# A change to a kernel

A Trainium2 kernel in raw Bass. Each change is traced through the code before it is run; then its result is given, and at the end why.

## The inputs

From the reference program:

~~~python
D_MODEL = 1024
BATCH = 1
SEQ = 512
DEPTH = 2
HEAD_DIM = 64
N_HEADS = D_MODEL // HEAD_DIM
N_MIXERS = 4
GROUP_HEADS = N_HEADS // N_MIXERS
GROUP_WIDTH = GROUP_HEADS * HEAD_DIM
D_FF = 4 * D_MODEL
NORM_EPS = 1e-6
Q_BLOCK = 128
NEG_INF = -1e30
FORCE = 1e30
TINY = 1e-30
N_BUCKETS = 32
MAX_DISTANCE = 128
N_BIAS_HEADS = 3 * GROUP_HEADS
MOBA_BLOCK = 256
MOBA_TOPK = 3
MOBA_Q_CHUNK = 64
NSA_KV_DIM = HEAD_DIM
CMP_LEN = 32
CMP_STRIDE = 16
CMP_HIDDEN = 256
SLC_LEN = 64
SLC_TOPN = 4
WINDOW = 512
DIFF_HALF = HEAD_DIM // 2
SPLIT_SIZES = ((GROUP_WIDTH,) * 3
               + (GROUP_WIDTH,) * 3
               + (GROUP_WIDTH,)
               + (NSA_KV_DIM,) * 6
               + (3 * GROUP_HEADS,)
               + (GROUP_WIDTH,) * 3)
D_IN = sum(SPLIT_SIZES)
D_FF_2 = 2816
D_POOL = 256
POOL_WINDOWS = (2, 4, 8, 16)
POOL_GROUP = D_POOL // len(POOL_WINDOWS)
D_CONV = 256
CONV_WIDTH = 3
NA_HEADS = 8
NA_HEAD_DIM = 64
D_NA = NA_HEADS * NA_HEAD_DIM
def setup_inputs(seed=0):
    out = dict(first_inputs(seed))
    for name, value in second_inputs(seed + 1).items():
        if name != "x":
            out[name + "_2"] = value
    return out
def setup_inputs(seed=0):
    import zlib
    import numpy as np
    out = dict(_drawn_inputs(seed))
    spreads = {}
    factors = {'cmp_pos_k': 23.094,
     'cmp_pos_v': 3.044,
     'diff_lambda': 15.2,
     'pool_scale_2': 3.249,
     'rpb_2': 64.0}
    for name, (base, spread) in spreads.items():
        noise = np.random.default_rng([zlib.crc32(name.encode()), seed]).standard_normal(out[name].shape)
        drawn = base * np.exp(spread * noise) if base else spread * noise
        out[name] = jnp.asarray(drawn.astype(out[name].dtype))
    for name, factor in factors.items():
        out[name] = (out[name] * factor).astype(out[name].dtype)
    return out
~~~

## The kernel

This version passes the check below. Parts that the changes do not touch are left out, as marked.

~~~python
import math
from contextlib import ExitStack
import numpy as np
import concourse.bass as bass
from concourse import mybir
ALU = mybir.AluOpType
ACT = mybir.ActivationFunctionType
AX = mybir.AxisListType
F32 = mybir.dt.float32
F32R = mybir.dt.float32r
P = 128
DEPTH = 2
SEQ = 512
D_MODEL = 1024
NT = SEQ // P
NC = D_MODEL // P
HEAD = 64
HEADS = 4
GROUP = HEADS * HEAD
PAIRS = HEADS // 2
D_FF = 4 * D_MODEL
D_FF2 = 2816
NORM_EPS = 1e-6
LN_EPS = 1e-5
TINY = 1e-30
NEG = -1e30
N_BUCKETS, MAX_DISTANCE = 32, 128
CMP_LEN, CMP_STRIDE, CMP_HIDDEN = 32, 16, 256
N_CMP = (SEQ - CMP_LEN) // CMP_STRIDE + 1
CMP_PAD = 32
SLC_LEN, SLC_TOPN = 64, 4
N_SLC = SEQ // SLC_LEN
DIFF_HALF = HEAD // 2
ALPHA = (2.0 * DEPTH) ** 0.25
POOL_WINDOWS = (2, 4, 8, 16)
GRID_W = 64
GRID_H = SEQ // GRID_W
NA_HEADS, NA_PAIRS = 8, 4
NA_COLS = 16
RPB_W = 2 * NA_COLS - 1
RPB_H = 2 * GRID_H - 1
RPB_PAD = 32
RPB_SIZE = NA_HEADS * GRID_H * RPB_W + 2 * RPB_PAD
NA_TILES = ((0, 2), (0, 3), (1, 3), (2, 2))
NA_KEYS = [n * P for _, n in NA_TILES]
NA_REACH = 3 * NA_COLS
NA_EDGE = 2 * NA_COLS
NA_BIAS = GRID_H * (NA_REACH + 2 * NA_EDGE)
assert GRID_W == NT * NA_COLS and NA_COLS * GRID_H == P
PART = 8
# ... lines 51 to 53 left out
SLOTS = 4
BLOCKS_AT = 12 * SEQ
PIECE = NC * P
R_ATT, R_CMP, R_OUT = 2, 2, NC // SLOTS
R_UP, R_DOWN = PART // SLOTS, NC // SLOTS
ROUND_SB, ROUND_MB, ROUND_DF, ROUND_CMP = 0, R_ATT, 2 * R_ATT, 3 * R_ATT
ROUND_OUT = ROUND_CMP + R_CMP
ROUND_MLP = ROUND_OUT + R_OUT
R_PART1 = R_UP + R_DOWN
ROUNDS1 = ROUND_MLP + PARTS1 * R_PART1
R_GU = [2 * n // SLOTS for n in PARTS2]
ROUNDS_FFN = sum(R_GU) + len(PARTS2) * R_DOWN
ROUND_PROJ = ROUNDS_FFN
ROUND_NA = ROUND_PROJ + 1
# ... lines 68 to 71 left out
GP_SETUP = NC // 2
GP_OUT = 3 * R_ATT * 2
GP_MLP = GP_OUT + NC // 2
GP_PART1 = (PART + NC) // 2
GPS1 = GP_MLP + PARTS1 * GP_PART1
GP_FFN = sum(PARTS2) + len(PARTS2) * NC // 2
GP_PROJ = GP_FFN
GP_NA = GP_PROJ + 2
# ... lines 80 to 87 left out
ST_FINAL = 1 + DEPTH * STAGES1
# ... lines 89 to 91 left out
ST_END = ST_B2 + DEPTH * STAGES2
T5_LOADS = 3 * PAIRS
LAG = 3
STATS = 8
U = 2 * NT
MAPS_MB, MAPS_DF, MAPS_NS = 0, 2 * U, 6 * U
MAPS1 = 10 * U
NORM_MB, NORM_NS = 0, 2 * U
NORMS1 = 6 * U
TR_SB, TR_MB, TR_DF, TR_NS = 0, 2 * U, 4 * U, 6 * U
TRS1 = 10 * U
def columns(**widths):
    at, out = 0, {}
    for name, w in widths.items():
        out[name] = (at, at + w)
        at += w
    return out, at
CONST, CONST_W = columns(ident=P, ones=P, neg_rows=12, head_ones=P, strict=SEQ, cover=N_SLC, past=NT * N_SLC,
# ... lines 110 to 113 left out
def emit(nc, x_in, weights, const_in, bucket_in, par1_in, par2_in, table_in, rpb_in, out):
    with ExitStack() as ctx:
        def sb(name, shape, dtype=F32):
            return ctx.enter_context(nc.sbuf_tensor(name, shape, dtype))
        def sem(name):
            return ctx.enter_context(nc.semaphore(name))
        bias_scratch = nc.dram_tensor("bias_scratch", (12, P, SEQ + P), F32, kind="Internal").ap()
# ... lines 121 to 127 left out
        const = sb("const", [P, CONST_W])
        par1 = sb("par1", [P, PAR1_W])
        par2 = sb("par2", [P, PAR2_W])
        with ExitStack() as hidden_ctx:
            hidH = hidden_ctx.enter_context(nc.sbuf_tensor("hidH", [P, PART, SEQ], F32R))
            hidL = hidden_ctx.enter_context(nc.sbuf_tensor("hidL", [P, PART, SEQ], F32R))
        with ExitStack() as blocks_ctx:
            blocks_ctx.enter_context(nc.sbuf_tensor("below_blocks", [P, BLOCKS_AT], F32))
            blkH = blocks_ctx.enter_context(nc.sbuf_tensor("blkH", [P, CMP_LEN + 1, HEAD], F32R))
            blkL = blocks_ctx.enter_context(nc.sbuf_tensor("blkL", [P, CMP_LEN + 1, HEAD], F32R))
# ... lines 138 to 140 left out
        def c(name):
            return const[:, CONST[name][0]:CONST[name][1]]
        def p1(name):
            return par1[:, PAR1[name][0]:PAR1[name][1]]
        def p2(name):
            return par2[:, PAR2[name][0]:PAR2[name][1]]
        ident, ones = c("ident"), c("ones")
        space = big[:, :].rearrange("p (f s) -> p f s", s=SEQ)
        place = [0]
        def cut(n):
            place[0] += n
            assert place[0] <= 32 * SEQ
            return big[:, place[0] - n:place[0]]
# ... lines 154 to 175 left out
        def flat2(a):
            return a[:, :, :].rearrange("p t d -> p (t d)")
# ... lines 178 to 180 left out
        def sb_unit(bufs, hh, t):
            at = P * t * (t + 1) // 2
            return bufs[hh][:, at:at + (t + 1) * P]
# ... lines 184 to 194 left out
        def bit(n):
            place2[0] += n
            assert place2[0] <= 1024
            return small[:, place2[0] - n:place2[0]]
# ... lines 199 to 220 left out
        def bank(name):
            return ctx.enter_context(nc.psum_tensor(name, [P, SEQ], F32))
        acc = [bank("acc0"), bank("acc1")]
        scp = [bank("score0"), bank("score1")]
        trp = [bank("trans0"), bank("trans1")]
        outp, spare = bank("outp"), bank("spare")
        w_loaded = [sem(f"w_loaded{s}") for s in range(SLOTS)]
        pieces_done = sem("pieces_done")
        evacuated = [sem("evacuated0"), sem("evacuated1")]
        const_rest = sem("const_rest")
        const_loaded, x_loaded, table_loaded = sem("const_loaded"), sem("x_loaded"), sem("table_loaded")
        par_loaded, rpb_loaded = sem("par_loaded"), sem("rpb_loaded")
# ... lines 233 to 258 left out
            sem("ns_turned"), sem("blocks_ready"), sem("hid_copied"), sem("hid_sq"),
            sem("hid_poly"), sem("hid_exp"), sem("gelu_ready"))
        cmp_kv, cmp_copied, cmp_scores, cmp_shift, cmp_exp, pc_ready, pc_turned, pc_copied, imp_ready = (
            sem("cmp_kv"), sem("cmp_copied"), sem("cmp_scores"), sem("cmp_shift"), sem("cmp_exp"),
            sem("pc_ready"), sem("pc_turned"), sem("pc_copied"), sem("imp_ready"))
        gate_exp = sem("gate_exp")
        silu_ready = sem("silu_ready")
        pooled, pool_mm = sem("pooled"), sem("pool_mm")
        out_turned, out_copied = sem("out_turned"), sem("out_copied")
        def big_pad(n, wide):
            return prob[:, :, :].rearrange("p b s -> p (b s)")[:, n * wide:(n + 1) * wide]
        block = ctx.enter_context(nc.Block())
        def settle(eng, *waits):
            waits = [(s, eng.compute_val(value)) for s, value in waits]
            eng.wait_ge(const_loaded, 16)
            for s, value in waits:
                eng.wait_ge(s, value)
        def begin(eng, stage):
            settle(eng, *[(end, stage) for end in (pe_end, act_end, dve_end, pool_end)])
        def finish(eng, end):
            eng.drain().then_inc(end, 1)
        @block.sync
        def _(sp):
            first = CONST["neg_rows"][1]
            sp.dma_start(const[:, 0:first], const_in[:, 0:first]).then_inc(const_loaded, 16)
            sp.dma_start(space[:, 0:2 * NT, :].rearrange("p (t h) s -> p t (h s)", t=NT),
                         x_in.rearrange("(t p) d -> p t d", p=P)).then_inc(x_loaded, 16)
            def piece(offset, width, slot, split):
                if split is not None:
                    sp.wait_ge(split_done, split)
                sp.dma_start(wraw[:, slot, 0:width], bass.AP(weights.tensor, offset, [[width, P], [1, width]])
                             ).then_inc(w_loaded[slot], 16)
            size = P * PIECE
            for s in range(SLOTS):
                piece(s * size, PIECE, s, None)
            sp.dma_start(const[:, first:], const_in[:, first:]).then_inc(const_rest, 16)
            with sp.Fori(1, DEPTH * ROUNDS1) as r:
                for s in range(SLOTS):
                    piece(r * (SLOTS * size) + s * size, PIECE, s, r * SLOTS + s - SLOTS + 1)
            ffn = []
            for n, r_gu in zip(PARTS2, R_GU):
                ffn += [(r_gu, PIECE), (R_DOWN, n * P)]
            runs = ffn + [(1 + NA_PAIRS + R_OUT, PIECE)] + ffn
            layer_size = sum(k * SLOTS * P * w for k, w in runs)
            with sp.Fori(0, DEPTH) as layer:
                at, rounds = DEPTH * ROUNDS1 * SLOTS * size, ROUND_B2
                for k, w in runs:
                    with sp.Fori(0, k) as r:
                        for s in range(SLOTS):
                            piece(layer * layer_size + r * (SLOTS * P * w) + (at + s * P * w), w, s,
                                  layer * (ROUNDS2 * SLOTS) + r * SLOTS + ((rounds - 1) * SLOTS + s + 1))
                    at += k * SLOTS * P * w
                    rounds += k
            for s in range(SLOTS):
                last = DEPTH * (ROUNDS1 * SLOTS * size + layer_size)
                piece(last + s * size, PIECE, s, (ROUND_B2 + DEPTH * ROUNDS2 - 1) * SLOTS + s + 1)
        @block.tensor
        def _(pe):
            def product(slot, rnd, accum, n=NC, hi=opH, lo=opL, ready=None):
                pe.wait_ge(split_done, rnd * SLOTS + slot + 1)
                for k in range(n):
                    if ready is not None:
                        pe.wait_ge(*ready(k))
                    w = slice(k * P, (k + 1) * P)
                    pe.matmul(accum[:, :], wH[:, slot, w], hi[:, k, :], start=k == 0, stop=False)
                    pe.matmul(accum[:, :], wH[:, slot, w], lo[:, k, :], start=False, stop=False)
                    mm = pe.matmul(accum[:, :], wL[:, slot, w], hi[:, k, :], start=False, stop=k == n - 1)
                mm.then_inc(pieces_done, 1)
            def group(j, rnd, gp, n=NC, hi=opH, lo=opL, ready=None):
                pe.wait_ge(evacuated[j % 2], gp + j // 2)
                product(j, rnd, acc[j % 2], n, hi, lo, ready)
            def four(rnd, gp, n=NC, hi=opH, lo=opL, ready=None):
                for j in range(SLOTS):
                    group(j, rnd, gp, n, hi, lo, ready if j == 0 else None)
            def down(rounds, gps, hids, n):
                for r in range(R_DOWN):
                    four(r + rounds, r * 2 + gps, n, hidH, hidL,
                         (lambda k: (hid_ready, hids + k + 1)) if r == 0 else None)
            def op_ready(n):
                return lambda k: ((op_lo, op_lo_pool)[k % 2], n * (NC // 2) + (k // 2 + 1))
            def norm(n):
                settle(pe, (stat_ready, n + 1))
                pe.matmul(scp[0][:, :], ones, stat, start=True, stop=True).then_inc(summed, 1)
                finish(pe, pe_end)
            def layer_norm(n):
                settle(pe, (ln_stat_ready, n + 1))
                pe.matmul(scp[0][:, :], ones, stat, start=True, stop=True).then_inc(ln_summed, 1)
                for k in range(NC):
                    pe.wait_ge(ln_squared, n * NC + k + 1)
                    mm = pe.matmul(scp[1][:, :], ones, squares[:, k, :], start=k == 0, stop=k == NC - 1)
                mm.then_inc(ln_var, 1)
                finish(pe, pe_end)
            def project(it, rnd, gp, ready=None):
                group(0, rnd, gp, ready=ready)
                group(1, rnd, gp)
                pe.wait_ge(qk_ready, it + 1)
                def rest():
                    pe.wait_ge(v_ready, it + 1)
                    for t in range(NT):
                        mm = pe.transpose(spare[:, t * P:(t + 1) * P], vT[:, t * P:(t + 1) * P], ident)
                    mm.then_inc(v_turned, 1)
                    group(3, rnd, gp)
                    pe.wait_ge(v_copied, it + 1)
                return {1: lambda: group(2, rnd, gp), 2: rest}
            def turn_probs(m, width, tb):
                if m >= 2:
                    pe.wait_ge(pt_ready, tb + m - 1)
                for j in range(width // P):
                    mm = pe.transpose(trp[m % 2][:, j * P:(j + 1) * P], m_prob[0][:, j * P:(j + 1) * P], ident)
                mm.then_inc(transposed, 1)
            m_prob = [None]
            def apply_values(m, tb, hh, t, width, values, first=True, last=True, extra=None):
                pe.wait_ge(pt_ready, tb + m + 1)
                o = outp[HEAD * hh:HEAD * (hh + 1), t * P:(t + 1) * P]
                if extra is not None:
                    pe.matmul(o, extra[0], extra[1], start=True, stop=False)
                n = width // P
                for j in range(n):
                    mm = pe.matmul(o, values(j), probT[:, m % 2, j * P:(j + 1) * P],
                                   start=first and extra is None and j == 0, stop=last and j == n - 1)
                mm.then_inc(pv_done, 1)
            def softmax_maps(mb, nb, tb, maps, after={}):
                n = len(maps)
                for i in range(n + LAG + 1):
                    if i < n:
                        q, k, width = maps[i][:3]
                        if i >= 2:
                            pe.wait_ge(biased, mb + i - 1)
                        pe.matmul(scp[i % 2][:, 0:width], q, k, start=True, stop=True).then_inc(scores_ready, 1)
                    turned, applied = i - LAG, i - LAG - 1
                    if 0 <= turned < n:
                        pe.wait_ge(normed, nb + turned + 1)
                        m_prob[0] = prob[:, turned % 4, :]
                        turn_probs(turned, maps[turned][2], tb)
                    if applied >= 0:
                        _, _, width, args = maps[applied]
                        apply_values(applied, tb, width=width, **args)
                    if i in after:
                        after[i]()
            def half_of(a, hh):
                return a[HEAD * hh:HEAD * (hh + 1)]
            def q_tile(hh, t):
                return half_of(qT, hh)[:, t * P:(t + 1) * P]
            def v_head(hh):
                return lambda j: v_nat[:, j, HEAD * hh:HEAD * (hh + 1)]
            def stick_breaking(layer, pair):
                it = layer * 6 + pair
                after = project(it, layer * ROUNDS1 + pair + ROUND_SB, layer * GPS1 + pair * 2 + GP_SETUP,
                                op_ready(layer * SPLITS1))
                ub, tb = layer * (2 * U) + pair * U, layer * TRS1 + pair * U + TR_SB
                units = [(hh, t) for hh in range(2) for t in range(NT)]
                for i, (hh, t) in enumerate(units):
                    if i >= 2:
                        pe.wait_ge(sb_z, ub + i - 1)
                    pe.matmul(scp[i % 2][:, 0:(t + 1) * P], q_tile(hh, t), half_of(kT, hh)[:, 0:(t + 1) * P],
                              start=True, stop=True).then_inc(sb_scores, 1)
                for step in (1, 2):
                    after[step]()
                for i in range(U + 1):
                    if i < U:
                        hh, t = units[i]
                        if t == 0:
                            pe.wait_ge(sb_prob, layer * 4 + pair * 2 + hh + 1)
                        m_prob[0] = sb_unit(sb_t, hh, t)
                        turn_probs(i, (t + 1) * P, tb)
                    if i >= 1:
                        hh, t = units[i - 1]
                        apply_values(i - 1, tb, hh, t, (t + 1) * P, v_head(hh))
                finish(pe, pe_end)
            def moba(layer, pair):
                it = layer * 6 + pair + 2
                after = project(it, layer * ROUNDS1 + pair + ROUND_MB,
                                layer * GPS1 + pair * 2 + (GP_SETUP + 2 * R_ATT))
                softmax_maps(layer * MAPS1 + pair * U + MAPS_MB, layer * NORMS1 + pair * U + NORM_MB,
                             layer * TRS1 + pair * U + TR_MB,
                             [(q_tile(hh, t), half_of(kT, hh)[:, 0:(t + 1) * P], (t + 1) * P,
                               dict(hh=hh, t=t, values=v_head(hh))) for hh in range(2) for t in range(NT)], after)
                finish(pe, pe_end)
            def differential(layer, pair):
# ... lines 438 to 444 left out
                for i in range(U + LAG + 1):
                    if i < U:
                        hh, t = units[i]
                        for half in range(2):
# ... lines 449 to 452 left out
                            pe.matmul(scp[half][:, 0:(t + 1) * P], qT[at:at + DIFF_HALF, t * P:(t + 1) * P],
                                      kT[at:at + DIFF_HALF, 0:(t + 1) * P], start=True, stop=True
                                      ).then_inc(scores_ready, 1)
                    turned, applied = i - LAG, i - LAG - 1
# ... lines 457 to 465 left out
                pe.wait_ge(df_sq, layer * PAIRS + pair + 1)
                pe.matmul(spare[:, :], c("head_ones"), score[:, 0, :], start=True, stop=True).then_inc(df_sum, 1)
                finish(pe, pe_end)
            def nsa_select(layer):
                rnd = layer * ROUNDS1 + ROUND_CMP
                for i, to in ((1, acc[0]), (2, acc[1]), (3, spare)):
                    for t in range(NT):
                        mm = pe.transpose(to[:, t * P:(t + 1) * P], side[:, i, t * P:(t + 1) * P], ident)
                    mm.then_inc(ns_turned, 1)
                pe.wait_ge(blocks_ready, layer + 1)
# ... lines 476 to 489 left out
                settle(pe, (hid_out, layer + 1))
                for h in range(2):
                    mm = pe.transpose(scp[1][:, h * HEAD:(h + 1) * HEAD], rows[0:HEAD, 1, h * P:(h + 1) * P],
                                      ident[0:HEAD, 0:HEAD])
                mm.then_inc(hid_turned, 1)
                pe.wait_ge(gelu_ready, layer * 2 + 2)
                for half in range(2):
                    for h in range(2):
                        pe.matmul(half_of(scp[0], half)[:, 0:N_CMP], p1("w2k")[:, h * HEAD:(h + 1) * HEAD],
                                  gx[:, h, 0:N_CMP], start=h == 0, stop=h == 1)
                for h in range(2):
                    mm = pe.matmul(scp[1][:, 0:HEAD], h1v[:, h, :, :].rearrange("p a b -> p (a b)"),
                                   p1("w2v")[:, h * HEAD:(h + 1) * HEAD], start=h == 0, stop=h == 1)
                mm.then_inc(cmp_kv, 1)
                pe.wait_ge(cmp_copied, layer + 1)
                for t in range(NT):
                    for pair in range(PAIRS):
                        at = (t * PAIRS + pair) * 2 * CMP_PAD
                        mm = pe.matmul(trp[0][:, at:at + 2 * CMP_PAD], side[:, 4 + pair, t * P:(t + 1) * P],
                                       kc_diag[:, :], start=True, stop=True)
                mm.then_inc(cmp_scores, 1)
                for n, src, to in ((0, pc, trp[1]), (1, pcg, trp[0])):
                    pe.wait_ge(pc_ready, layer * 2 + n + 1)
                    for t in range(NT):
                        mm = pe.transpose(to[:, t * P:(t + 1) * P], src[:, t, :, :].rearrange("p a b -> p (a b)"),
                                          ident)
                    mm.then_inc(pc_turned, 1)
                    if n == 0:
                        pe.wait_ge(pc_copied, layer * 2 + 1)
                        for t in range(NT):
                            mm = pe.matmul(scp[0][:, t * N_SLC:(t + 1) * N_SLC], pcT[:, t * P:(t + 1) * P],
                                           c("cover"), start=True, stop=True)
                        mm.then_inc(imp_ready, 1)
                finish(pe, pe_end)
            def nsa_pair(layer, pair):
                pe.wait_ge(pair_ready, layer * PAIRS + pair + 1)
                maps = []
                for hh in range(2):
                    for t in range(NT):
                        cols = slice(0, (t + 1) * P)
                        maps.append((q_tile(hh, t), half_of(side[:, 1, :], hh)[:, cols], (t + 1) * P,
                                     dict(hh=hh, t=t, values=lambda j: vs_nat[:, j, HEAD:2 * HEAD], last=False,
                                          extra=(vc_pair[:, HEAD * hh:HEAD * (hh + 1)],
                                                 pcT[:, t * P:(t + 1) * P]))))
                        maps.append((q_tile(hh, t), half_of(side[:, 2, :], hh)[:, cols], (t + 1) * P,
                                     dict(hh=hh, t=t, values=lambda j: vw_nat[:, j, HEAD:2 * HEAD], first=False)))
                softmax_maps(layer * MAPS1 + pair * (2 * U) + MAPS_NS, layer * NORMS1 + pair * (2 * U) + NORM_NS,
                             layer * TRS1 + pair * (2 * U) + TR_NS, maps)
                finish(pe, pe_end)
            def neighbourhood(layer, pair):
                it = layer * NA_PAIRS + pair + DEPTH * 6
                after = project(it, layer * ROUNDS2 + pair + (ROUND_B2 + ROUND_NA),
                                layer * GPS2 + pair * 2 + (GP_B2 + GP_NA))
                softmax_maps(layer * (4 * U) + pair * U + DEPTH * MAPS1, layer * (4 * U) + pair * U + DEPTH * NORMS1,
                             layer * (4 * U) + pair * U + DEPTH * TRS1,
                             [(q_tile(hh, t), half_of(kT, hh)[:, k0 * P:(k0 + n) * P], n * P,
                               dict(hh=hh, t=t, values=lambda j, hh=hh, k0=k0: v_head(hh)(k0 + j)))
                              for hh in range(2) for t, (k0, n) in enumerate(NA_TILES)], after)
                finish(pe, pe_end)
            def ffn(split, rounds, gps, hids):
                for part, (r_gu, n) in enumerate(zip(R_GU, PARTS2)):
                    with pe.Fori(0, r_gu) as r:
                        four(r + rounds, r * 2 + gps, ready=op_ready(split) if part == 0 else None)
                    down(rounds + r_gu, gps + n, hids, n)
                    rounds, gps, hids = rounds + r_gu + R_DOWN, gps + n + NC // 2, hids + n
                finish(pe, pe_end)
            pe.wait_ge(const_loaded, 16)
            pe.wait_ge(x_loaded, 16)
            for k in range(NC):
                if k >= 2:
                    pe.wait_ge(evacuated[k % 2], k // 2)
                for t in range(NT):
                    at = t * D_MODEL + k * P
                    mm = pe.transpose(acc[k % 2][:, t * P:(t + 1) * P], big[:, at:at + P], ident)
                mm.then_inc(x_turned, 1)
            pe.wait_ge(table_loaded, 32)
            pe.matmul(scp[0][0:12, 0:SEQ], tab33[:, :], bucket[:, 0:SEQ], start=True, stop=True)
            pe.matmul(scp[1][0:12, 0:P], tab33[:, :], bucket[:, SEQ:SEQ + P], start=True, stop=True
                      ).then_inc(vec_ready, 1)
            pe.wait_ge(vec_copied, 1)
            finish(pe, pe_end)
            with pe.Fori(0, DEPTH) as layer:
                stage = layer * STAGES1 + 1
                norm(layer * 2)
                with pe.Fori(0, PAIRS) as pair:
                    stick_breaking(layer, pair)
                with pe.Fori(0, PAIRS) as pair:
                    moba(layer, pair)
                with pe.Fori(0, PAIRS) as pair:
                    differential(layer, pair)
                begin(pe, stage + ST_NSA)
                nsa_select(layer)
                with pe.Fori(0, PAIRS) as pair:
                    begin(pe, stage + pair + ST_NSP)
                    nsa_pair(layer, pair)
                with pe.Fori(0, R_OUT) as r:
                    four(layer * ROUNDS1 + r + ROUND_OUT, layer * GPS1 + r * 2 + (GP_SETUP + GP_OUT),
                         ready=op_ready(layer * SPLITS1 + 1))
                finish(pe, pe_end)
                norm(layer * 2 + 1)
                with pe.Fori(0, PARTS1) as part:
                    rounds = layer * ROUNDS1 + part * R_PART1 + ROUND_MLP
                    gps = layer * GPS1 + part * GP_PART1 + (GP_SETUP + GP_MLP)
                    with pe.Fori(0, R_UP) as r:
                        four(r + rounds, r * 2 + gps, ready=op_ready(layer * SPLITS1 + 2))
                    down(rounds + R_UP, gps + PART // 2, layer * (PARTS1 * PART) + part * PART, PART)
                finish(pe, pe_end)
            norm(2 * DEPTH)
            with pe.Fori(0, DEPTH) as layer:
                stage = layer * STAGES2 + ST_B2
                rounds, gps = layer * ROUNDS2 + ROUND_B2, layer * GPS2 + GP_B2
                hids = layer * (2 * sum(PARTS2)) + DEPTH * PARTS1 * PART
                ffn(layer * SPLITS2 + (SPLIT_B2 - 1), rounds, gps, hids)
                layer_norm(layer * 3)
                four(rounds + ROUND_PROJ, gps + GP_PROJ, ready=op_ready(layer * SPLITS2 + SPLIT_B2))
                finish(pe, pe_end)
                with pe.Fori(0, NA_PAIRS) as pair:
                    neighbourhood(layer, pair)
                begin(pe, stage + ST_POOL)
                for i in range(2):
                    settle(pe, (pooled, layer * 2 + i + 1))
                    for g in range(2):
                        mm = pe.matmul(half_of(scp[i], g)[:, :], half_of(p2("pool_w"), g)[:, i * HEAD:(i + 1) * HEAD],
                                       half_of(side[:, i, :], g), start=True, stop=True)
                    mm.then_inc(pool_mm, 1)
                finish(pe, pe_end)
                with pe.Fori(0, R_OUT) as r:
                    four(rounds + r + ROUND_OUT2, gps + r * 2 + GP_OUT2,
                         ready=op_ready(layer * SPLITS2 + (SPLIT_B2 + 1)))
                finish(pe, pe_end)
                layer_norm(layer * 3 + 1)
                ffn(layer * SPLITS2 + (SPLIT_B2 + 2), rounds + ROUND_FFN2, gps + GP_FFN2, hids + sum(PARTS2))
                layer_norm(layer * 3 + 2)
            begin(pe, ST_END)
            for n in range(2 * NT):
                t, half = n // 2, n % 2
                if n >= 2:
                    pe.wait_ge(out_copied, n - 1)
                for k in range(NC // 2):
                    mm = pe.transpose(acc[n % 2][:, k * P:(k + 1) * P],
                                      xT[:, half * NC // 2 + k, t * P:(t + 1) * P], ident)
                mm.then_inc(out_turned, 1)
        @block.scalar
        def _(act):
            def copy(to, src, scale=1.0):
                return act.activation(to, src, ACT.Copy, scale=scale)
            def power(rs, src, scale, eps, n_ready):
                act.activation(rs, src, ACT.Ln, scale=scale, bias=eps)
                act.drain()
                act.activation(rs, rs, ACT.Exp, scale=-0.5).then_inc(n_ready, 1)
            def op_high(src, k, n=None):
                if n is not None:
                    act.wait_ge(op_raw, n * NC + k + 1)
                copy(opH[:, k, :], src[:, k, :]).then_inc(op_hi, 1)
            def norm(n):
                act.wait_ge(summed, n + 1)
                power(rows[:, 0, :], scp[0][:, :], 1.0 / D_MODEL, eps_norm, rstd_ready)
            def norm_high(n, to):
                for k in range(NC):
                    op_high(to, k, n)
            def layer_norm(n):
                for k in range(NC):
                    act.wait_ge(centred, n * NC + k + 1)
                    act.activation(squares[:, k, :], xT[:, k, :], ACT.Square).then_inc(ln_squared, 1)
                act.wait_ge(ln_var, n + 1)
                power(rows[:, 0, :], scp[1][:, :], 1.0 / D_MODEL, eps_ln, ln_rstd)
            def shift(n, which):
                for k in range(NC):
                    act.wait_ge(ln_scaled, n * NC + k + 1)
                    bias = p2("ln_b")[:, which * NC + k:which * NC + k + 1]
                    act.activation(opH[:, k, :], xT[:, k, :], ACT.Identity, bias=bias)
                    act.activation(xT[:, k, :], xT[:, k, :], ACT.Identity, bias=bias).then_inc(op_hi, 1)
                finish(act, act_end)
            def project(done, scale, to_side, side_scale, it, by_column=False):
                def out_of(j, to, s, order=None):
                    settle(act, (pieces_done, done + j + 1))
                    src = acc[j % 2][:, :]
                    if by_column and order == "tiles":
                        src = src.rearrange("p (r t c) -> p r t c", r=GRID_H, t=NT)
                        to = to.rearrange("p (t r c) -> p r t c", r=GRID_H, t=NT)
                    elif by_column and order == "columns":
                        src = src.rearrange("p (r c) -> p r c", r=GRID_H)
                        to = to.rearrange("p (c r) -> p r c", r=GRID_H)
                    return copy(to, src, s).then_inc(evacuated[j % 2], 1)
                out_of(0, qT, scale, "tiles")
                out_of(1, kT, 1.0, "columns")
                act.drain().then_inc(qk_ready, 1)
                def value():
                    out_of(2, vT, 1.0, "columns")
                    act.drain().then_inc(v_ready, 1)
                def by_token():
                    act.wait_ge(v_turned, it + 1)
                    copy(flat2(v_nat), spare[:, :]).then_inc(v_copied, 1)
                def fourth():
                    out_of(3, side[:, to_side, :].rearrange("p a s -> p (a s)"), side_scale)
                return {1: value, 2: by_token, 3: fourth}
            def probs_out(m, width, tb):
                if m >= 2:
                    act.wait_ge(pv_done, tb + m - 1)
                act.wait_ge(transposed, tb + m + 1)
                copy(probT[:, m % 2, 0:width], trp[m % 2][:, 0:width]).then_inc(pt_ready, 1)
            def softmax_exp(m, width, mb, to):
                act.wait_ge(biased, mb + m + 1)
                act.activation(to[:, 0:width], score[:, m % 2, 0:width], ACT.Exp,
                               bias=negmax[:, m % STATS:m % STATS + 1], scale=-1.0,
                               accum_out=denom[:, m % STATS:m % STATS + 1]).then_inc(exped, 1)
            def softmax_maps(mb, tb, widths, after={}):
                n = len(widths)
                for i in range(n + LAG):
                    if i < n:
                        if i >= 4:
                            act.wait_ge(transposed, tb + i - 3)
                        softmax_exp(i, widths[i], mb, prob[:, i % 4, :])
                    if i >= LAG:
                        probs_out(i - LAG, widths[i - LAG], tb)
                    if i in after:
                        after[i]()
# ... lines 707 to 722 left out
                def weights_of(hh):
                    act.wait_ge(sb_arg, heads + hh + 1)
                    act.activation(sb_t[hh], sb_t[hh], ACT.Exp).then_inc(sb_prob, 1)
# ... lines 726 to 732 left out
            def moba(layer, pair):
                after = project(layer * (ROUNDS1 * SLOTS) + pair * SLOTS + ROUND_MB * SLOTS, HEAD ** -0.5,
                                bass.ds(pair + 2, 1), 1.0, layer * 6 + pair + 2)
                softmax_maps(layer * MAPS1 + pair * U + MAPS_MB, layer * TRS1 + pair * U + TR_MB, causal, after)
                finish(act, act_end)
# ... lines 738 to 758 left out
            def nsa_select(layer):
# ... lines 760 to 788 left out
                act.activation(pc[:, :, :, 0:N_CMP].rearrange("p t h n -> p (t h) n"),
                               pcg[:, :, :, 0:N_CMP].rearrange("p t h n -> p (t h) n"), ACT.Exp
                               ).then_inc(cmp_exp, 1)
                for n, src in enumerate((trp[1], trp[0])):
                    act.wait_ge(pc_turned, layer * 2 + n + 1)
                    if n == 1:
# ... lines 795 to 797 left out
            def nsa_pair(layer, pair):
                softmax_maps(layer * MAPS1 + pair * (2 * U) + MAPS_NS, layer * TRS1 + pair * (2 * U) + TR_NS,
                             [w for w in causal for _ in range(2)])
                finish(act, act_end)
            def neighbourhood(layer, pair):
                after = project(layer * (ROUNDS2 * SLOTS) + pair * SLOTS + (ROUND_B2 + ROUND_NA) * SLOTS, HEAD ** -0.5,
                                bass.ds(pair, 1), 1.0, layer * NA_PAIRS + pair + DEPTH * 6, by_column=True)
                softmax_maps(layer * (4 * U) + pair * U + DEPTH * MAPS1, layer * (4 * U) + pair * U + DEPTH * TRS1,
                             NA_KEYS * 2, after)
                finish(act, act_end)
            def ffn(stage, rounds, count):
                begin(act, stage)
                for r_gu, n in zip(R_GU, PARTS2):
                    with act.Fori(0, r_gu) as r:
                        for j in range(2):
                            settle(act, (pieces_done, r * SLOTS + rounds * SLOTS + 2 * j + 1),
                                   *[(evacuated[1], r * 2 + count)][j:])
                            act.activation(evac[:, j, :], acc[0][:, :], ACT.Silu).then_inc(evacuated[0], 1)
                            act.drain().then_inc(silu_ready, 1)
                    rounds, count = rounds + r_gu + R_DOWN, count + n + NC // 2
                finish(act, act_end)
# ... lines 819 to 831 left out
            def store_bias(head, done):
                act.dma_start(bias_scratch[head:head + HEADS],
                              vec[head:head + HEADS].unsqueeze(1).to_broadcast([HEADS, P, SEQ + P])).then_inc(done, 16)
            def load_t5(to, head, heads):
                act.dma_start(to, bass.AP(bias_scratch.tensor, head * (P * (SEQ + P)) + (P - 1),
                                          [[SEQ + P - 1, P], [P * (SEQ + P), heads], [1, SEQ]])
                              ).then_inc(t5_loaded, 16)
# ... lines 839 to 845 left out
            store_bias(2 * HEADS, bias_stored)
            act.wait_ge(const_rest, 16)
            finish(act, act_end)
            with act.Fori(0, DEPTH) as layer:
# ... lines 850 to 954 left out
        def _(dve):
            def split(rnd, slot):
                dve.wait_ge(w_loaded[slot], rnd * 16 + 32)
                dve.wait_ge(pieces_done, rnd * SLOTS + slot + 1)
                split_piece(slot)
            def split_piece(slot):
                dve.tensor_copy(wH[:, slot, :], wraw[:, slot, :])
                dve.drain()
                dve.tensor_tensor(wL[:, slot, :], wraw[:, slot, :], wH[:, slot, :].bitcast(F32), ALU.subtract
                                  ).then_inc(split_done, 1)
            def split_round(rnd):
                for s in range(SLOTS):
                    split(rnd, s)
            def chunk_low(src, n, k):
                settle(dve, (op_hi, n * NC + k + 1))
                dve.tensor_tensor(opL[:, k, :], src[:, k, :], opH[:, k, :].bitcast(F32), ALU.subtract
                                  ).then_inc(op_lo, 1)
            def op_low(src, n):
                for k in range(0, NC, 2):
                    chunk_low(src, n, k)
            def norm(n, gain, to, at):
                dve.wait_ge(rstd_ready, n + 1)
                for k in range(NC):
                    dve.scalar_tensor_tensor(to[:, k, :], xT[:, k, :], gain[:, k:k + 1], rows[:, 0, :],
                                             ALU.mult, ALU.mult).then_inc(op_raw, 1)
                    if k % 2 == 0 and k > 0:
                        chunk_low(to, at, k - 2)
                chunk_low(to, at, NC - 2)
            def layer_norm(n, which, at):
                dve.wait_ge(ln_summed, n + 1)
                for k in range(NC):
                    dve.scalar_tensor_tensor(xT[:, k, :], scp[0][:, :], -1.0 / D_MODEL, xT[:, k, :],
                                             ALU.mult, ALU.add).then_inc(centred, 1)
                dve.drain()
                dve.wait_ge(ln_rstd, n + 1)
                for k in range(NC):
                    dve.scalar_tensor_tensor(xT[:, k, :], xT[:, k, :],
                                             p2("ln_g")[:, which * NC + k:which * NC + k + 1], rows[:, 0, :],
                                             ALU.mult, ALU.mult).then_inc(ln_scaled, 1)
                    if k % 2 and k > 1:
                        chunk_low(xT, at, k - 3)
                chunk_low(xT, at, NC - 2)
                finish(dve, dve_end)
            def out_chunk(chunk):
                return mixT[:, chunk, :].rearrange("p a s -> p (a s)")
            def bias_map(m, width, mb, bias, selected=None):
                waits = [(scores_ready, mb + m + 1)]
                if m >= 2:
                    waits.append((exped, mb + m - 1))
                if selected is not None:
                    waits.append((sel_ready, selected))
                settle(dve, *waits)
                to, src = score[:, m % 2, 0:width], scp[m % 2][:, 0:width]
                if len(bias.shape) == 3:
                    to, src = (a.rearrange("p (k r) -> p k r", r=GRID_H) for a in (to, src))
                dve.tensor_tensor_reduce(to, src, bias, -1.0, 3e38,
                                         ALU.add, ALU.min, negmax[:, m % STATS:m % STATS + 1]).then_inc(biased, 1)
            def reciprocal_of(m, mb, gate=None):
                col = slice(m % STATS, m % STATS + 1)
                dve.wait_ge(exped, mb + m + 1)
                dve.tensor_scalar(denom[:, col], denom[:, col], TINY, None, ALU.max)
                dve.drain()
                if gate is None:
                    return dve.reciprocal(recip[:, col], denom[:, col])
                dve.reciprocal(recip[:, col], denom[:, col])
                dve.drain()
                return dve.tensor_tensor(recip[:, col], recip[:, col], gate, ALU.mult)
            def splits(rnd):
                split(rnd, 0)
                return {step: lambda step=step: split(rnd, step) for step in (1, 2, 3)}
            def second_third(after):
                return {1: lambda: (after[1](), after[2]()), 3: after[3]}
# ... lines 1027 to 1039 left out
            def heads_out(tb, count, chunk):
                dve.wait_ge(pv_done, tb + count)
                dve.tensor_scalar(out_chunk(chunk), outp[:, :], 1.0, None, ALU.mult)
                finish(dve, dve_end)
            def t5_cols(a, hh, t):
                return a[:, hh, SEQ - (t + 1) * P:SEQ]
            units = [(hh, t) for hh in range(2) for t in range(NT)]
            def t5_wait(eng, layer, n):
                settle(eng, (t5_loaded, layer * (T5_LOADS * 16) + n * 16 + 32))
            def stick_breaking(layer, pair):
# ... lines 1050 to 1053 left out
                for i, (hh, t) in enumerate(units):
                    w = (t + 1) * P
                    dve.wait_ge(sb_scores, ub + i + 1)
                    dve.tensor_tensor(sb_unit(sb_z_buf, hh, t), scp[i % 2][:, 0:w], c("strict")[:, SEQ - w:SEQ], ALU.add
                                      ).then_inc(sb_z, 1)
                dve.drain()
# ... lines 1060 to 1072 left out
            def moba(layer, pair):
                after = second_third(splits(layer * ROUNDS1 + pair + ROUND_MB))
                t5_wait(dve, layer, pair)
                softmax_maps(layer * MAPS1 + pair * U + MAPS_MB,
                             [((t + 1) * P, t5_cols(pair_bias, hh, t), None, None) for hh, t in units], after)
                heads_out(layer * TRS1 + pair * U + TR_MB, U, bass.ds(pair + 2, 1))
# ... lines 1079 to 1112 left out
            def nsa_select(layer):
# ... lines 1114 to 1156 left out
                def flat(a):
                    return a[:, :, :, 0:N_CMP].rearrange("p t h n -> p (t h) n")
                def spread(a):
                    return a.unsqueeze(2).to_broadcast([P, NT * HEADS, N_CMP])
                dve.wait_ge(cmp_scores, layer + 1)
                dve.tensor_tensor(flat(pcg), trp[0][:, :].rearrange("p (a n) -> p a n", n=CMP_PAD)[:, :, 0:N_CMP],
                                  flat(cmp_bias), ALU.add)
                dve.drain()
# ... lines 1165 to 1203 left out
            def gates_of(branch):
                g = gates[:, :, branch * HEADS:(branch + 1) * HEADS]
                return g.unsqueeze(3).to_broadcast([P, NT, HEADS, N_CMP])
# ... lines 1207 to 1236 left out
            def add_tile(rounds, r, j, scale):
                dve.wait_ge(pieces_done, r * SLOTS + rounds * SLOTS + j + 1)
                x = xT[:, bass.ds(r * SLOTS + j, 1), :].rearrange("p a s -> p (a s)")
                if scale is None:
                    ins = dve.tensor_tensor(x, acc[j % 2][:, :], x, ALU.add)
                else:
                    ins = dve.scalar_tensor_tensor(x, x, scale, acc[j % 2][:, :], ALU.mult, ALU.add)
                ins.then_inc(evacuated[j % 2], 1)
            def add_out(rounds, scale=None):
                with dve.Fori(0, R_OUT) as r:
                    for j in range(SLOTS):
                        add_tile(rounds, r, j, scale)
                        split(r + rounds, j)
            def hidden_tile(a, tile):
                return a[:, bass.ds(tile, 1), :].rearrange("p a s -> p (a s)")
            def hidden_low(tile, value):
                dve.tensor_tensor(hidden_tile(hidL, tile), value, hidden_tile(hidH, tile).bitcast(F32), ALU.subtract
                                  ).then_inc(hid_ready, 1)
# ... lines 1255 to 1402 left out
        def _(pool):
# ... lines 1404 to 1416 left out
            def stat_stage(stage, gp, ready, squared):
                begin(pool, stage)
                add_chunks(gp, ready, squared)
                finish(pool, pool_end)
            def out_stage(stage, n, gp, ready, squared):
                begin(pool, stage)
                op_low(mixT, n)
                add_chunks(gp, ready, squared)
                finish(pool, pool_end)
            def idle(stage):
                finish(pool, pool_end)
            causal = [(t + 1) * P for hh in range(2) for t in range(NT)]
            def op_low(src, n):
                for k in range(1, NC, 2):
                    settle(pool, (op_hi, n * NC + k + 1))
                    pool.tensor_tensor(opL[:, k, :], src[:, k, :], opH[:, k, :].bitcast(F32), ALU.subtract
                                       ).then_inc(op_lo_pool, 1)
            def low_stage(stage, src, n):
                begin(pool, stage)
                op_low(src, n)
                finish(pool, pool_end)
# ... lines 1438 to 1470 left out
            with pool.Fori(0, DEPTH) as layer:
# ... lines 1472 to 1484 left out
                    def select(n):
                        hh, t = n // NT, n % NT
                        w = (t + 1) * P
                        if n >= 2:
                            pool.wait_ge(biased, mb + 2 * (n - 2) + 1)
                        pool.tensor_tensor(
                            sel_bias[:, n % 2, 0:w].rearrange("p (j k) -> p j k", k=SLC_LEN),
                            pair_bias[:, hh, SEQ - w:SEQ].rearrange("p (j k) -> p j k", k=SLC_LEN),
                            sel_neg[:, t, 0:w // SLC_LEN].unsqueeze(2).to_broadcast([P, w // SLC_LEN, SLC_LEN]),
                            ALU.add).then_inc(sel_ready, 1)
# ... lines 1495 to 1497 left out
                gps = layer * GPS1 + GP_SETUP
                out_stage(stage + ST_OUT, layer * SPLITS1 + 1, gps + GP_OUT, stat_ready, True)
                low_stage(stage + ST_NORM2, mixT, layer * SPLITS1 + 2)
                stat_stage(stage + ST_MLP, gps + (GPS1 - NC // 2), stat_ready, True)
            low_stage(ST_FINAL, xT, DEPTH * SPLITS1)
            with pool.Fori(0, DEPTH) as layer:
# ... lines 1504 to 1508 left out
                def na_bias(pair):
                    begin(pool, stage + pair + ST_NA)
                    settle(pool, (rpb_loaded, layer * (GRID_H * 16) + GRID_H * 16))
                    for hh in range(2):
                        rel = rpb_raw[:, bass.ds(pair * 2 + hh, 1)].rearrange("p o r k -> p (o r) k")
                        for to, cols, mask in ((first_bias[:, hh], slice(NA_COLS, NA_REACH), "mask_first"),
                                               (inner_bias[:, hh], slice(0, NA_REACH), "mask_inner"),
                                               (last_bias[:, hh], slice(0, NA_EDGE), "mask_last")):
                            pool.tensor_tensor(to, rel[:, :, cols],
                                               c(mask).unsqueeze(1).to_broadcast(list(to.shape)), ALU.add)
                    pool.drain().then_inc(bias_ready, 1)
# ... lines 1520 to 1531 left out
def _bucket(n):
    exact = N_BUCKETS // 2
    nf = np.maximum(n, 1).astype(np.float32)
    large = exact + (np.log(nf / np.float32(exact)) / np.float32(math.log(MAX_DISTANCE / exact))
                     * np.float32(N_BUCKETS - exact)).astype(np.int32)
    return np.where(n < exact, n, np.minimum(large, N_BUCKETS - 1))
def _constants():
    a = np.zeros((P, CONST_W), np.float32)
    def put(name, v):
        lo, hi = CONST[name]
        a[:v.shape[0], lo:hi] = v.reshape(v.shape[0], -1)
    p, m = np.arange(P)[:, None], np.arange(SEQ)[None]
    put("ident", np.eye(P))
    put("ones", np.ones((P, P)))
    put("head_ones", np.kron(np.eye(2), np.ones((HEAD, HEAD))))
    put("strict", np.where(p + SEQ - P - m >= 1, 0.0, NEG))
    start = np.arange(CMP_PAD)[:, None] * CMP_STRIDE
    s0 = np.arange(N_SLC)[None] * SLC_LEN
    cover = np.clip(np.minimum(start + CMP_LEN - 1, s0 + SLC_LEN - 1) - np.maximum(start, s0) + 1, 0, None) / CMP_LEN
    cover[N_CMP:] = 0
    put("cover", np.tile(cover, (HEADS, 1)))
# ... lines 1553 to 1574 left out
    def put(w):
        k = w.shape[0] // P
        out.append(w.reshape(k, P, P).transpose(1, 0, 2).reshape(-1))
# ... lines 1578 to 1582 left out
        def cols(i, pair):
            return w[:, at[i] + pair * P:at[i] + (pair + 1) * P]
# ... lines 1585 to 1605 left out
        def ffn(name):
            f0 = 0
            for n in PARTS2:
                for f in range(f0, f0 + n):
                    for part in ("gate", "up"):
                        put(g[f"{name}_w_{part}_2"][l][:, f * P:(f + 1) * P])
                for d in range(NC):
                    put(g[f"{name}_w_down_2"][l][f0 * P:(f0 + n) * P, d * P:(d + 1) * P])
                f0 += n
# ... lines 1615 to 1629 left out
def _parameters(g):
    a = np.zeros((DEPTH, P, PAR1_W), np.float32)
    b = np.zeros((DEPTH, P, PAR2_W), np.float32)
    def put(to, cols, l, name, v):
        lo, hi = cols[name]
        to[l, :, lo:hi] = v.reshape(P, -1)
    def chunks(v):
        return v.reshape(-1, P).T
    for l in range(DEPTH):
# ... lines 1639 to 1642 left out
        put(a, PAR1, l, "subln", np.tile(g["diff_subln"][l], 2))
        init = 0.8 - 0.6 * math.exp(-0.3 * l)
        put(a, PAR1, l, "lam_init", np.tile(np.array([init, 1.0 - init], np.float32), (P, 1)))
        put(a, PAR1, l, "lam", np.tile(g["diff_lambda"][l].reshape(1, -1), (P, 1)))
# ... lines 1647 to 1654 left out
def kernel(**inputs):
# ... lines 1656 to 1659 left out
    const, bucket = _constants()
# ... lines 1661 to 1674 left out
    args = [nc.dram_tensor(n, a.shape, mybir.dt.from_np(a.dtype), kind="ExternalInput").ap() for n, a in arrays.items()]
    out = nc.dram_tensor("out_x", (SEQ, D_MODEL), F32, kind="ExternalOutput").ap()
# ... lines 1677 to 1680 left out
~~~

## The check

Each version is built for the chip and then run in the instruction-level simulator with its race detector on. The run must end, and the outputs must be finite and agree with the reference within bounds. A version can fail by a data race, a semaphore race, a deadlock, NaN or inf, wrong values, a read of memory that it has not written, or a refusal by the build. The simulator fills memory that was never written with NaN and refuses most reads of bytes that still belong to an earlier tile.

## Change 1, to the kernel above

~~~diff
--- before.py
+++ after.py
@@ -336,17 +336,25 @@
                          (lambda k: (hid_ready, hids + k + 1)) if r == 0 else None)
             def op_ready(n):
                 return lambda k: ((op_lo, op_lo_pool)[k % 2], n * (NC // 2) + (k // 2 + 1))
+            def stay_busy(n):
+                for _ in range(n):
+                    pe.matmul(trp[0][:, :], ident, c("strict"), start=True, stop=True)
             def norm(n):
+                stay_busy(4)
                 settle(pe, (stat_ready, n + 1))
                 pe.matmul(scp[0][:, :], ones, stat, start=True, stop=True).then_inc(summed, 1)
+                stay_busy(6)
                 finish(pe, pe_end)
             def layer_norm(n):
+                stay_busy(3)
                 settle(pe, (ln_stat_ready, n + 1))
                 pe.matmul(scp[0][:, :], ones, stat, start=True, stop=True).then_inc(ln_summed, 1)
+                stay_busy(2)
                 for k in range(NC):
                     pe.wait_ge(ln_squared, n * NC + k + 1)
                     mm = pe.matmul(scp[1][:, :], ones, squares[:, k, :], start=k == 0, stop=k == NC - 1)
                 mm.then_inc(ln_var, 1)
+                stay_busy(6)
                 finish(pe, pe_end)
             def project(it, rnd, gp, ready=None):
                 group(0, rnd, gp, ready=ready)
@@ -567,6 +575,7 @@
             pe.matmul(scp[1][0:12, 0:P], tab33[:, :], bucket[:, SEQ:SEQ + P], start=True, stop=True
                       ).then_inc(vec_ready, 1)
             pe.wait_ge(vec_copied, 1)
+            pe.wait_ge(const_rest, 16)
             finish(pe, pe_end)
             with pe.Fori(0, DEPTH) as layer:
                 stage = layer * STAGES1 + 1
~~~

### Trace

1. The diff, hunk by hunk.
   - `stay_busy(n)` is new on the tensor engine: `n` matmuls of `ident` by `c("strict")` into all of `trp[0]`, with no increment.
   - `norm` gains 4 of them before its settle and 6 before `finish`.
   - `layer_norm` gains 3 before its settle, 2 after the mean matmul, and 6 before `finish`.
   - The prologue gains `pe.wait_ge(const_rest, 16)`, between the `vec_copied` wait and `finish`.

2. Operand legality. `ident` is 128 columns of `const` and `strict` is `strict=SEQ`, 512 columns; both are F32 over 128 partitions. The output is `[P, SEQ]` F32: 512 × 4 = 2048 bytes per partition. The Trainium skill puts one bank at 2 KiB and one matmul output within one bank, so it fits exactly. The shapes match the existing `ones, stat` matmul. `c` and `trp` are defined in the enclosing scope before the engine blocks.

3. Are the `strict` bytes loaded before the first read? The first DMA covers `const[:, 0:first]` with `first = CONST["neg_rows"][1]`. The order is ident, ones, neg_rows, head_ones, strict, so `strict` starts 128 columns past `first`. It arrives with `const[:, first:]`, which increments `const_rest` by 16. The first `stay_busy` is in `norm(0)`, inside the loop after the prologue. The new wait for 16 precedes it in the tensor queue, and 16 is the full count of that one DMA. Without the wait this would be an unwritten read; with it the question closes.

4. Can that wait hang or be ambiguous? The sync engine issues the DMA after four `piece(s * size, PIECE, s, None)` calls, none of which waits. It therefore does not depend on any tensor instruction. The only printed increment of `const_rest` is this DMA, and the scalar engine already waits on it for 16. Neither waiter changes its value.

5. Values. Output row m is the sum over p of ident[p,m] × strict[p,n]. The entries are 0 or -1e30: 0 × -1e30 is a zero and 1 × -1e30 is finite in fp32. There is no infinity or NaN. No consumer is added for the result.

6. Does the first group of 4 in `norm` overwrite `trp[0]` while another engine still reads it? For layer 0, no printed prologue line uses `trp`; transposes go to `acc`, and the table product goes to `scp`. For `norm(1)`, the previous use is `nsa_pair`. Its maps number 16. Reader: `copy(probT..., trp[m % 2]...).then_inc(pt_ready, 1)`. In `softmax_maps` the last trips call `apply_values(14)` and `apply_values(15)`, which wait for `pt_ready` at tb+15 and tb+16. The last reader of `trp[0]` is m=14, so its copy is complete before the tensor engine goes on to `four` and `norm`.

7. The same for `norm(2)`, at layer 1: between it and `norm(1)` come only `four` and `down`, on `acc`. `norm(4)` follows the same kind of work. Each group of 6 at the end of one `norm` meets the next group of 4 on the same engine, with no reader between.

8. `nsa_select` also puts compressed scores and turned `pcg` into `trp[0]`, read by vector and scalar engines. Part of those readers is left out. `begin(pe, stage + pair + ST_NSP)` then waits for all four engines' ends before `nsa_pair`, and a `norm` comes only after that.

9. `layer_norm`. The first call follows `ffn`, with no reader of `trp` since layer 1's `nsa_pair` or an earlier neighbourhood. `neighbourhood` has 8 maps; `apply_values(6)` and `(7)` again wait for `pt_ready`. Pool uses `scp`, and the output projection and ffn use `acc`. The 2 matmuls after `ln_summed` run while the vector engine reads `scp[0]`; `trp[0]` is another bank, so no collision arises.

10. Do the trailing 6 spoil the next user of `trp[0]`? After `norm(0)` that is stick-breaking's `turn_probs(0)`, on the same engine. The Trainium skill says matmuls start and complete in program order, so the transposes land later, and `transposed` rises on the transpose. Could `start=True` clear the written-bits of an open group? Groups in `scp[0]` and `scp[1]` are in other banks, and `trp[0]` holds no accumulation across a norm.

11. Increments. `summed`, `ln_summed` and `ln_var` still hang on their original matmuls, since `mm.then_inc(ln_var, 1)` precedes the last `stay_busy`, which does not rebind `mm`. `finish` drains once, so stage counts stand. The scalar and vector engines see their signals no later than the data they cover.

12. Weighing. No fault emerges. The riskiest access is the early overwrite of `trp[0]` after attention, closed by `pe.wait_ge(pt_ready, tb + m + 1)`; the next is the read of `strict`, closed by the `const_rest` wait. Left-out scalar and vector lines could hold another use of `trp[0]`, but the printed lines show none. The version is expected to pass.

Verdict before the run: it passes the check (chance of passing: 93 in 100).

### Result

The version passed the check. It also gave the right result on a Trainium2 chip.

## Why change 1 passed

A near version failed with a data race:

~~~text
RaceCondition: Single-core race (core 0)
READ(const) without proper synchronization with prior op WRITE(const) that updates const_rest to 16, but this READ only waited on const_rest >= 0. The prior op is SDMA packets on HWDGE queue of SP (qSPDynamicHW) engines 0,1,2,3,4,5,6,7,8,9,10,11,12,13,14,15 (#6 on engine 0).
Prior Instruction I-58 :  SP DMACopy out=[dt.float32@const_set+268:[[2180, 128], [1, 1912]]] in=[dt.float32@in_const_set+268:[[2180, 128], [1, 1912]]] queue=qSPDynamicHW mode=Copy oob_is_err=True cce_op=AluOpType.bypass single_packet=False ant_dge_precooked=True  update:S[const_rest]+=16
[cut]
~~~

From that version to this one:

~~~diff
--- before.py
+++ after.py
@@ -576,4 +576,5 @@
                       ).then_inc(vec_ready, 1)
             pe.wait_ge(vec_copied, 1)
+            pe.wait_ge(const_rest, 16)
             finish(pe, pe_end)
             with pe.Fori(0, DEPTH) as layer:
~~~

The added matmuls in `stay_busy` read `c("strict")`, which lies in the second constants DMA, `const[:, first:]`. Widths 128 + 128 + 12 put `first` at 268, and `head_ones` puts `strict` at column 396. The `stay_busy(4)` in `norm(0)` stands before its `settle`, and the tensor engine's earlier waits cover only `const_loaded`, `x_loaded`, `evacuated`, the table and `vec_copied`. None of these orders that second DMA. `pe.wait_ge(const_rest, 16)` before the prologue's `finish` does.

The near version lacks just that line. Its message names I-58, the SP DMA writing 1912 columns from 268, and a READ of `const` that waited only on `const_rest >= 0`. The print cuts off the reader; it is likely the first `stay_busy` matmul. The rule is in the message, and the Trainium skill agrees: a DMA's data has landed only at the full completion count.

The other risk, overwriting `trp[0]`, is held by `pe.wait_ge(pt_ready, tb + m + 1)`: with 16 maps in `nsa_pair`, m = 14 is the last user of `trp[0]`, and its copy is waited for. Later transposes into `trp[0]` are issued by the same engine, whose matmuls complete in program order.

The trace in hindsight. The forecast was right. Step 3 decided it: `strict` begins 128 columns past `first`, in the DMA counted by `const_rest`, and the near version's race confirms that without the wait the read is unordered. Step 11 is false in "see their signals no later than the data they cover": the increment fires when the matmul completes, so the signal comes no earlier than the data. Step 3 named the fault an unwritten read; the check reported it as a data race. Step 7 is too wide in "Each group of 6": it holds from `norm(1)` to `norm(2)` and from `norm(3)` to `norm(4)`, while after `norm(0)` and `norm(2)` the attention stages use and read `trp[0]` before the next group of 4, which step 6 covers. Step 12 ranked `trp[0]` above `strict`; the only failure shown is on `strict`. The pass settles the doubt about `trp[0]` readers for the simulator. Step 8 rested partly on left-out readers in `nsa_select`, though the printed `begin` for each pair closes it.

To carry over. When added filler work reads a constant earlier on an engine, find which DMA loads those columns and check that this engine has already waited for that DMA's full count, or for a signal that another engine raised after such a wait. For a scratch PSUM bank, check that its last reader's signal is waited for before the first filler write.
